# A change to a kernel

A Trainium2 kernel in raw Bass for eight cores. Each change is traced through the code before it is run; then its result is given, and at the end why.

## The inputs

From the reference program:

~~~python
D_MODEL = 2048
BATCH = 1
SEQ = 512
DEPTH = 1
D_A = D_MODEL // 2
D_B = D_MODEL // 2
A_HEADS = 8
A_EXPAND = D_A // A_HEADS
A_DV = D_A // A_HEADS
A_CHUNK = 64
B_HEADS = 16
B_KV_HEADS = 4
B_GROUP = B_HEADS // B_KV_HEADS
B_HEAD_DIM = D_B // B_HEADS
KV_DIM = B_KV_HEADS * B_HEAD_DIM
CMP_BLOCK = 32
CMP_STRIDE = 16
CMP_HIDDEN = 256
SLC_BLOCK = 64
SLC_TOP_N = 16
SLC_WEIGHTS = (1.0, 2.0, 2.0, 2.0, 1.0)
WINDOW = 512
Q_BLOCK = 128
ROPE_THETA = 500000.0
ROPE_DIM = B_HEAD_DIM // 4
D_FF = ((8 * D_MODEL // 3 + 255) // 256) * 256
EPS = 1e-6
NEG_INF = -1e30
FORCE_BONUS = 1e4
IN_SPLITS = (D_A, D_A, D_A, D_A, D_B, KV_DIM, KV_DIM, KV_DIM, KV_DIM, KV_DIM, KV_DIM, 3 * B_HEADS, D_MODEL, D_MODEL)
IN_COLS = 4 * D_A + D_B + 6 * KV_DIM + 3 * B_HEADS + 2 * D_MODEL
kernel_name = "hgrn2_nsa_parallel_hybrid_block"
_drawn_inputs = setup_inputs
def setup_inputs(seed: int = 0) -> dict:
    key = jax.random.key(seed)
    ks = jax.random.split(key, 32)
    L = DEPTH
    def nrm(k, shape, scale):
        return jax.random.normal(k, shape, jnp.float32) * scale
    def gain(k, shape):
        return 1.0 + 0.1 * jax.random.normal(k, shape, jnp.float32)
    flat = CMP_BLOCK * B_HEAD_DIM
    return {
        "x": nrm(ks[0], (BATCH, SEQ, D_MODEL), 1.0),
        "pre_mix_g": gain(ks[1], (L, D_MODEL)),
        "w_in": nrm(ks[2], (L, D_MODEL, IN_COLS), D_MODEL ** -0.5),
        "lb_table": nrm(ks[3], (L + 1, D_A), 0.5),
        "a_norm_g": gain(ks[4], (L, D_A)),
        "cmp_pe_k": nrm(ks[5], (L, CMP_BLOCK, B_HEAD_DIM), 0.1),
        "cmp_w1_k": nrm(ks[6], (L, flat, CMP_HIDDEN), flat ** -0.5),
        "cmp_b1_k": nrm(ks[7], (L, CMP_HIDDEN), 0.01),
        "cmp_w2_k": nrm(ks[8], (L, CMP_HIDDEN, B_HEAD_DIM), CMP_HIDDEN ** -0.5),
        "cmp_b2_k": nrm(ks[9], (L, B_HEAD_DIM), 0.01),
        "cmp_pe_v": nrm(ks[10], (L, CMP_BLOCK, B_HEAD_DIM), 0.1),
        "cmp_w1_v": nrm(ks[11], (L, flat, CMP_HIDDEN), flat ** -0.5),
        "cmp_b1_v": nrm(ks[12], (L, CMP_HIDDEN), 0.01),
        "cmp_w2_v": nrm(ks[13], (L, CMP_HIDDEN, B_HEAD_DIM), CMP_HIDDEN ** -0.5),
        "cmp_b2_v": nrm(ks[14], (L, B_HEAD_DIM), 0.01),
        "w_proj_a": nrm(ks[15], (L, D_A, D_MODEL), D_A ** -0.5),
        "w_proj_b": nrm(ks[16], (L, D_B, D_MODEL), D_B ** -0.5),
        "w_out": nrm(ks[17], (L, D_MODEL, D_MODEL), D_MODEL ** -0.5),
        "post_mix_g": gain(ks[18], (L, D_MODEL)),
        "pre_ffn_g": gain(ks[19], (L, D_MODEL)),
        "w_gate": nrm(ks[20], (L, D_MODEL, D_FF), D_MODEL ** -0.5),
        "w_up": nrm(ks[21], (L, D_MODEL, D_FF), D_MODEL ** -0.5),
        "w_down": nrm(ks[22], (L, D_FF, D_MODEL), D_FF ** -0.5),
        "post_ffn_g": gain(ks[23], (L, D_MODEL)),
    }
def setup_inputs(seed=0):
    import zlib
    import numpy as np
    out = dict(_drawn_inputs(seed))
    spreads = {}
    factors = {'cmp_pe_k': 8.0, 'cmp_b1_k': 64.0, 'cmp_b2_k': 200.0, 'cmp_b1_v': 8.0, 'cmp_b2_v': 8.0}
    for name, (base, spread) in spreads.items():
        noise = np.random.default_rng([zlib.crc32(name.encode()), seed]).standard_normal(out[name].shape)
        drawn = base * np.exp(spread * noise) if base else spread * noise
        out[name] = __import__('jax').numpy.asarray(drawn.astype(out[name].dtype))
    for name, factor in factors.items():
        out[name] = (out[name] * factor).astype(out[name].dtype)
    return out
~~~

## The kernel

This version passes the check below. Parts that the changes do not touch are left out, as marked.

~~~python
from contextlib import ExitStack
import numpy as np
import concourse.bass as bass
from concourse import mybir
F32 = mybir.dt.float32
F32R = mybir.dt.float32r
BF16 = mybir.dt.bfloat16
U32 = mybir.dt.uint32
ALU = mybir.AluOpType
ACT = mybir.ActivationFunctionType
AX = mybir.AxisListType
CORES = 8
P = 128
T = 512
OWN = T // CORES
PAST = T - OWN
D = 2048
DT = D // P
FF = 5632
FT = FF // P
FB = FF // 512
NT = T // P
HEADS = 8
KV = 4
DH = 64
PAIRS = 8
NC = 32
CB = 31
LEVELS = 7
EPS = 1e-6
NEG = -1e30
KB = 1024
UNIT = 1024
# ... lines 34 to 42 stand in the diff
    ("F1", ("sg0", "sg1"), (2, 2, 2, 2, 2, 2, 2, 2)),
    ("K", ("qb0", "qb1"), (2, 2, 2, 2, 2, 2, 2, 2)),
    ("V", ("ma0", "ma1", "ma2", "ma3", "mb0", "mb1", "mb2", "mb3"), (4, 4, 4, 4, 4, 4, 4, 4)),
    ("I0", (), (2, 2, 2, 2, 2, 2, 2, 2)),
    ("I1", (), (2, 2, 2, 2, 2, 2, 2, 2)),
)
ROUND_NAMES = [r[0] for r in ROUNDS]
FILLERS = ["pb0", "pb1", "pb2", "pb3"]
OWN_BANK = {b: 4 - (n + 1) % 2 for n, b in enumerate(FILLERS)}
OWN_BLOCKS = [b for r in ROUNDS for b in r[1] if b[:2] != "w1"] + FILLERS
LATE = ["pa0", "pa1", "pa2", "pa3"]
NEXT_X = ((2,), (3,), (4, 5), (6,), (7,))
FEATURE = ("C", "F0", "F1", "K")
def n_units(name):
    if name[:2] in ("w1", "pa", "pb"):
        return 4
    return FT // 2 if name[0] == "d" else 8
def weight_stream():
    stream, rest = [], []
    for name, own, between in ROUNDS:
        rest += [(b, q) for b in own for q in range(n_units(b))]
# ... lines 64 to 68 left out
    order = FILLERS + LATE + [f"o{j}" for j in range(4)]
    for j in range(FB):
        order += [f"g{j}", f"u{j}"]
    order += [f"d{j}" for j in range(4)]
    for b in order:
        stream += [(b, q) for q in range(n_units(b))]
# ... lines 75 to 82 stand in the diff
    places = {}
    for n, b in enumerate(OWN_BLOCKS):
        end = AT[b, n_units(b) - 1]
        after = [s for s in STREAM[end + 1:] if s[0] in ROUND_NAMES]
# ... lines 87 to 90 left out
        else:
            places[(OWN_BLOCKS + LATE)[n + 1], 2, 0] = b
# ... lines 93 to 95 left out
STEPS = 2 * PAIRS
# ... lines 97 to 99 left out
SPREAD_AT = [("o0", q, 0) for q in (4, 5, 6, 7)] + [("g3", q, 0) for q in (4, 5, 6, 7)]
LAST_SCORE, LAST_VALUE = ("I0", 7), ("I1", 1)
LAST_OWN_X = ("mb3", 7)
# ... lines 103 to 105 left out
def step_of(name, q, s):
    if name in ("I0", "I1"):
        return 16 * int(name[1]) + 2 * q + s
    return None
def hybrid_block(nc, w, x_t, x_own, w_gate, vecs, consts, mask, rope_k, pe, w2, b2, g_post, g_postf, out):
    with ExitStack() as ctx:
        def sem(name):
            return ctx.enter_context(nc.semaphore(name))
# ... lines 114 to 120 stand in the diff
        XH = at("x_hi", [P, DT, T], F32R, 48)
        XL = at("x_lo", [P, DT, T], F32R, 80)
        XO = at("own_x_parts", [P, DT, P], F32R, 112)
        small_at = [120 * KB]
        def small(name, shape, dt=F32):
# ... lines 126 to 128 left out
            assert small_at[0] <= int(Z_AT * KB)
# ... lines 130 to 132 left out
        cmaskb = small("cmp_mask_bf", [P, PAIRS, NC], BF16)
# ... lines 134 to 137 left out
        lbt = small("lb_tmp", [P, 3, HEADS])
        lb = small("lb", [P, HEADS])
        olb = small("one_minus_lb", [P, HEADS])
# ... lines 141 to 163 left out
        def z(name, shape, dt, kb):
            return at(name, shape, dt, Z_AT + kb)
# ... lines 166 to 175 left out
        SM = z("merge_gates", [P, 2, 4, 4, OWN], F32, 0)
# ... lines 177 to 182 left out
        KD = [z("cmp_in_k", [P, KV, T + 2], F32, 28), z("cmp_in_v", [P, KV, T + 2], F32, 36.25)]
# ... lines 184 to 192 left out
        LP = z("prefix", [P, HEADS, OWN], F32, 34)
        KF = z("k_own", [P, HEADS, OWN], F32, 36)
        LX = z("suffix", [P, HEADS, OWN], F32, 38)
# ... lines 196 to 199 left out
        EB = z("decay_all", [P, HEADS, OWN], F32, 42)
        KDT = z("k_rest_by_token", [P, HEADS, NT, P], F32, 12)
        ATT = z("att", [P, HEADS, OWN], F32, 72)
        IT = z("in_by_token", [P, 2, NT, T], F32, 28)
        ST = z("state", [P, HEADS, P], F32, 52)
# ... lines 205 to 211 stand in the diff
        QL = z("q_lo", [P, 2 * PAIRS, OWN], F32R, 68)
        KH = z("keys_hi", [P, T], F32R, 4)
        KS = [z("keys_hi_over_lo", [P, KV, T], F32R, 28), z("keys_lo_over_hi", [P, KV, T], F32R, 44)]
        Vb = z("values", [P, NT, 2, KV, DH], F32, 52)
        PB = [z(f"probs{i}", [P, T], F32, 36 + 2 * i) for i in range(3)]
        PT = [z("probs_t0", [P, NT, P], F32, 42), z("probs_t1", [P, NT, P], F32, 60)]
# ... lines 218 to 238 stand in the diff
        x_in = [sem(f"x_in{i}") for i in range(8)]
        landed = [sem(f"unit_landed{r}") for r in range(RAW_BASE)] + x_in
        wg_in, mask_in_s = sem("wg_in"), sem("mask_landed")
        landed += [wg_in, mask_in_s]
        landed += [sem(f"unit_landed{r}") for r in range(len(landed), RAW_BASE + RAW_MORE)]
        hi_ready, lo_ready, unit_done, bank_done = sem("hi_ready"), sem("lo_ready"), sem("unit_done"), sem("bank_done")
        vec_in, con_in, cmp_in, kcs_in = (sem(n) for n in ("vec_in", "con_in", "cmp_in", "kcs_in"))
        half_summed = sem("half_summed")
        const_ok, x_hi, x_lo, xo_ready, sq_done, ssum_ready, sums_done, std_ready, rstd_ready = (sem(n) for n in (
            "const_ok", "x_hi_ready", "x_lo_ready", "xo_ready", "sq_done", "ssum_ready", "sums_done", "std_ready", "rstd_ready"))
        rdiag_ready, rrow_done, rrow_ready = sem("rdiag_ready"), sem("rrow_done"), sem("rrow_ready")
        lb_shifted, lb_exp, lb_ready = sem("lb_shifted"), sem("lb_exp"), sem("lb_ready")
        parts_hi, parts_lo = sem("parts_hi_ready"), sem("parts_lo_ready")
        glog_done, glog_out, glog_dup, gates_ready = (sem(n) for n in ("glog_done", "glog_out", "glog_dup", "gates_ready"))
        pre_taken, own_taken, own_roped, turn_done, turn_taken = (sem(n) for n in (
            "pre_taken", "own_taken", "own_roped", "turn_done", "turn_taken"))
        hidden_out, hidden_turned = sem("hidden_out"), sem("hidden_turned")
        kd_ready, kd_in, blocks_ready, gelu_done, w2_done, cmp_biased, crot_done, kc_ready, vct_done, vc_ready = (
            sem(n) for n in ("kd_ready", "kd_in", "blocks_ready", "gelu_done", "w2_done",
                             "cmp_biased", "crot_done", "kc_ready", "vct_done", "vc_ready"))
        f_taken, sig_done, kd_done, kdt_done, kdt_ready = (sem(n) for n in (
            "f_taken", "sig_done", "kd_done", "kd_turned", "kdt_ready"))
        own_f, ln_done, px_ready, dec_done, qk_ready, lev_done, att_taken, eb_ready, qe_ready = (sem(n) for n in (
            "own_f_ready", "ln_done", "px_ready", "dec_done", "qk_ready", "lev_done", "att_taken", "eb_ready", "qe_ready"))
        krot_done, k_ready, ks_ready = sem("krot_done"), sem("k_ready"), sem("keys_parts_ready")
# ... lines 264 to 280 stand in the diff
        slot_of, before, use_of = [], [], []
# ... lines 282 to 288 stand in the diff
        for u in range(len(STREAM)):
# ... lines 290 to 297 stand in the diff
            before.append(last.get(r))
            uses[r] = uses.get(r, 1 if RAW_BASE <= r < RAW_BASE + 10 else 0) + 1
            use_of.append(uses[r])
            last[r] = u
        def wait_split(engine, u):
            engine.wait_ge(lo_ready, SPLIT_NO[u] + 1)
# ... lines 304 to 314 left out
        def tiles4(t):
            return t.rearrange("p (a b) -> p a b", a=4)
# ... lines 317 to 389 left out
        def _(pe_):
            def mm(o, l, r, start, stop):
                return nc.tensor.matmul(o, l, r, start=start, stop=stop, skip_group_check=True)
# ... lines 393 to 399 left out
            def turn(name):
                n = OWN_BLOCKS.index(name)
                turn_slot()
                src = ob[n % 2]
# ... lines 404 to 494 left out
            def side(name, q, s):
# ... lines 496 to 583 left out
                if here == ("pb1", 1, 0):
# ... lines 585 to 587 left out
                    for h in range(HEADS):
                        o = ps[:, 7, h * OWN:(h + 1) * OWN]
                        mm(o, ST[:, h, :], QA[:, h, :], True, False)
                        done = mm(o, IT[DH:P, h // 4, NT - 1, (h % 4) * P:(h % 4 + 1) * P], ATT[DH:P, h, :], False, True)
# ... lines 592 to 620 left out
                if here == ("g0", 0, 0):
                    sum_out(3)
                    pe_.wait_ge(late_out, 4)
                    keep_warm(1, 8)
                    for c in range(4):
                        pe_.wait_ge(h_ready, c + 1)
                        if c == 0:
                            pe_.wait_ge(late_taken, 4)
# ... lines 629 to 632 left out
                        o.then_inc(ht_done, 1)
            def turn_late(n):
                pe_.wait_ge(late_out, n + 1)
                if n == 1:
                    pe_.wait_ge(own_taken, len(OWN_BLOCKS))
                if n >= 2:
                    pe_.wait_ge(late_taken, n - 1)
                for c in range(4):
                    o = mm(ps[:, 2 + n % 2, c * OWN:(c + 1) * OWN], ob[n % 2][:, c * P:(c + 1) * P], sum_halves, True, True)
                o.then_inc(late_turned, 1)
            def spread_gain(n):
                if n < 4:
# ... lines 645 to 651 stand in the diff
                row, cols = (GP, GPF)[n // 4], slice(n % 4 * T, (n % 4 + 1) * T)
                mm(ps[0:OWN, n // 4 * 2 + n % 2, :], ones[0:1, 0:OWN], row[0:1, cols], True, True).then_inc(gain_spread, 1)
            def sum_out(j):
                pe_.wait_ge(o_out, j + 1)
                if j == 0:
                    pe_.wait_ge(oa_ready, 1)
                if j >= 2:
                    pe_.wait_ge(o_sq, j - 1)
                    pe_.wait_ge(o_gained, j - 1)
                mm(ps[0:OWN, 6 + j % 2, :], sum_halves, ob[j % 2][:], True, True).then_inc(o_summed, 1)
            def turn_gate(j):
                pe_.wait_ge(gate_out, j + 1)
                if j < 2:
                    pe_.wait_ge(o_sq, 4)
                    pe_.wait_ge(o_gained, 4)
                else:
                    pe_.wait_ge(hid_ready, j - 1)
                for c in range(4):
                    o = mm(ps[:, 6 + j % 2, c * OWN:(c + 1) * OWN], og[j % 2][:, c * P:(c + 1) * P], sum_halves, True, True)
                o.then_inc(gate_turned, 1)
            def turn_up(j):
                pe_.wait_ge(up_out, j + 1)
# ... lines 674 to 683 left out
            def all_tokens(u, name, q):
                hi_w, lo_w = whi[SPLIT_NO[u] % SPLIT_RING], low[slot_of[u]]
                rnd = ROUND_NAMES.index(name)
                if (name, q) == ("C", 0):
                    for part, (w, x) in enumerate(((hi_w, XH), (hi_w, XL), (lo_w, XH))):
# ... lines 689 to 695 left out
                        for k in range(2):
                            for c in range(4):
                                done = mm(ps[:, c, :], w[:, k * T + c * P:k * T + (c + 1) * P], x[:, k, :], part + k == 0, False)
                    done.then_inc(unit_done, 1)
                    return
                for j in range(2):
# ... lines 702 to 707 left out
                    for c in range(4):
# ... lines 709 to 711 left out
                        if name in FEATURE:
                            ws = slice(j * T + c * P, j * T + (c + 1) * P)
                            mm(o, hi_w[:, ws], XH[:, k, :], k == 0, False)
                            mm(o, hi_w[:, ws], XL[:, k, :], False, False)
                            done = mm(o, lo_w[:, ws], XH[:, k, :], False, k == DT - 1)
                        else:
                            ws, tok = slice(j * T, (j + 1) * T), slice(c * P, (c + 1) * P)
                            mm(o, XH[:, k, tok], hi_w[:, ws], k == 0, False)
                            mm(o, XH[:, k, tok], lo_w[:, ws], False, False)
                            done = mm(o, XL[:, k, tok], hi_w[:, ws], False, k == DT - 1)
                        if k == DT - 1 and c < 3:
                            done.then_inc(bank_done, 1)
# ... lines 724 to 743 stand in the diff
                wait_split(pe_, u)
                if q == 0:
                    pe_.wait_ge(parts_lo, PARTS.index("cmp0") + x + 1)
# ... lines 747 to 749 left out
                for jl in range(4):
                    j = 4 * q + jl
                    ws = slice(2 * P * jl, 2 * P * (jl + 1))
                    hi, lo = (t[x][:, j].rearrange("p a b -> p (a b)") for t in (RH, RL))
                    mm(o, hi, hi_w[:, ws], j == 0, False)
                    mm(o, hi, lo_w[:, ws], False, False)
                    done = mm(o, lo, hi_w[:, ws], False, j == 15)
                done.then_inc(unit_done, 1)
            pe_.wait_ge(const_ok, 1)
            keep_warm(7, 16)
            for u, (name, q) in enumerate(STREAM):
                if name in ROUND_NAMES:
                    all_tokens(u, name, q)
                elif name in OWN_BLOCKS:
                    n = OWN_BLOCKS.index(name)
                    if name == "qa0":
                        pe_.wait_ge(xo_ready, q + 1)
                    if q == 0:
                        if name in OWN_BANK:
                            pe_.wait_ge(pre_taken, 28)
# ... lines 770 to 788 stand in the diff
                        pe_.wait_ge(turn_taken, turns[0])
# ... lines 790 to 806 stand in the diff
                        elif j == 1:
                            pe_.wait_ge(o_out, 4)
                        else:
# ... lines 810 to 818 stand in the diff
                        if j == 0:
                            pe_.wait_ge(gate_out, FB)
                        elif j == 1:
                            pe_.wait_ge(up_out, FB)
# ... lines 823 to 833 stand in the diff
            act_fn = nc.scalar.activation
            def load_root():
                act_fn(root_warm[:], zero[:], ACT.Sqrt)
            def split_hi(n):
# ... lines 838 to 840 left out
                r = slot_of[u]
                if n >= SPLIT_RING:
                    act.wait_ge(unit_done, SPLIT_UNITS[n - SPLIT_RING] + 1)
                act.wait_ge(landed[r], 16 * use_of[u])
                act_fn(whi[n % SPLIT_RING][:], raw[r][:], ACT.Copy).then_inc(hi_ready, 1)
# ... lines 846 to 914 left out
            def take_hidden(x):
                act.wait_ge(unit_done, AT[("w1k", "w1v")[x], 3] + 1)
                if x:
                    act.wait_ge(hidden_turned, 1)
                act_fn(CH[:], ps[0:KV * CB, 6 + x, 0:2 * P], ACT.Copy).then_inc(hidden_out, 1)
# ... lines 920 to 932 left out
            def norm_square(src, n, j, done, summed):
                act.wait_ge(summed, j + 1)
                act_fn(junk[:], src, ACT.Square, accum_out=ssq[:, n, j:j + 1]).then_inc(done, 1)
                act.drain()
# ... lines 937 to 945 stand in the diff
                    for g in NEXT_X[q]:
                        round_x(g)
                if here == ("C", 5):
                    act.wait_ge(wg_in, 16)
                    act_fn(wgs[:, :, 0], wgf[:], ACT.Copy).then_inc(parts_hi, 1)
# ... lines 951 to 953 left out
                if here in (("pb1", 0), ("o2", 0), ("d0", 4)):
# ... lines 955 to 961 left out
                if here == ("C", 7):
                    act.wait_ge(rrow_done, 1)
                    act_fn(RSTD[:], ps[:, 6, :], ACT.Copy).then_inc(rrow_ready, 1)
# ... lines 965 to 1012 left out
                if here == ("V", 6):
                    turned()
                    prob_turn[-1] = turns[0]
                    act_fn(flat(PCT[:, 0:4, :]), ps[0:NC, 5, :], ACT.Copy)
                    act_fn(flat(PCT[:, 4:8, :]), ps[0:NC, 7, :], ACT.Copy).then_inc(turn_taken, 1)
# ... lines 1018 to 1030 left out
                    else:
                        round_keys(int(what[1]))
                if here == ("I1", 2):
# ... lines 1034 to 1041 stand in the diff
                    act_fn(flat(ST[:, 4 * half:4 * half + 4, :]), ps[:, 6 + half, :], ACT.Copy).then_inc(st_ready, 1)
                if here == ("pb1", 1):
                    act.wait_ge(ro_done, 1)
                    act_fn(OSQ[:], ps[:, 7, :], ACT.Square).then_inc(osq_ready, 1)
# ... lines 1046 to 1053 stand in the diff
                    act.wait_ge(turn_done, turn_no[OWN_BLOCKS[n - 2 if n < 2 else -1]])
# ... lines 1055 to 1064 stand in the diff
                    act.wait_ge(gain_spread, n + 1)
                    act_fn(row[:, cols], ps[0:OWN, n // 4 * 2 + n % 2, :], ACT.Copy).then_inc(gain_ready, 1)
                if name[0] == "o" and q == 2 and name != "o0":
                    j = int(name[1]) - 1
                    norm_square(ps[0:OWN, 6 + j % 2, :], 0, j, o_sq, o_summed)
                if name[0] == "o" and q == 7:
                    j = int(name[1])
                    act.wait_ge(unit_done, AT[name, 7] + 1)
                    if j < 2:
                        act.wait_ge(late_turned, 3 + j)
                    else:
                        act.wait_ge(o_summed, j - 1)
                    act_fn(ob[j % 2][:], ps[:, 4 + j % 2, :], ACT.Copy).then_inc(o_out, 1)
# ... lines 1078 to 1087 stand in the diff
                    norm_root(1)
                    act.wait_ge(rh_half, 5)
                    act_fn(rh[DH:P, :], rn[0:OWN, 1:2], ACT.Copy)
                    act_fn(rh[0:DH, :], rn[0:OWN, 1:2], ACT.Copy).then_inc(rh_ready, 1)
                if name[0] == "g" and q == 7:
                    j = int(name[1:])
                    act.wait_ge(unit_done, AT[name, 7] + 1)
                    if j < 2:
                        act.wait_ge(o_summed, 3 + j)
                        act.wait_ge(rh_ready, 1)
                    else:
                        act.wait_ge(gate_turned, j - 1)
                    act_fn(og[j % 2][:], ps[:, 4 * (j % 2), :], ACT.Identity, scale=rh[:]).then_inc(gate_out, 1)
                if name[0] == "u" and q == 3:
                    j = int(name[1:])
                    act.wait_ge(gate_turned, j + 1)
# ... lines 1104 to 1113 stand in the diff
                if name[0] == "d" and q == FT // 2 - 1:
                    j = int(name[1])
                    act.wait_ge(unit_done, AT[name, q] + 1)
                    if j < 2:
                        act.wait_ge(gate_turned, FB - 1 + (1 - j))
                        act.wait_ge(gate_turned, FB)
                    else:
                        act.wait_ge(d_summed, j - 1)
                    act_fn(ob[j % 2][:], ps[:, j % 2, :], ACT.Copy).then_inc(d_out, 1)
# ... lines 1123 to 1131 left out
            for u, (name, q) in enumerate(STREAM):
                if not DIRECT[u]:
                    split_hi(SPLIT_NO[u] + LEAD)
# ... lines 1135 to 1138 left out
        def _(dve):
            tt, ts, stt = nc.vector.tensor_tensor, nc.vector.tensor_scalar, nc.vector.scalar_tensor_tensor
            MUL, ADD, SUB, MAX = ALU.mult, ALU.add, ALU.subtract, ALU.max
            def then():
                dve.drain()
# ... lines 1144 to 1153 left out
            def lo_part(dst, src, hi, ready, n, done):
                dve.wait_ge(ready, n)
                tt(dst, src, hi.bitcast(F32), SUB).then_inc(done, 1)
# ... lines 1157 to 1170 left out
            def blocks(x):
                dve.wait_ge(kd_in, 64)
                dve.wait_ge(cmp_in, 48)
                for kv in range(KV):
                    for jh in range(2):
                        src = KD[x][:, kv, 1 + 16 * jh:1 + 16 * jh + 16 * CB].rearrange("p (n s) -> p s n", s=16)[:, 0:16:2, :]
# ... lines 1177 to 1262 left out
            def side(name, q):
# ... lines 1264 to 1319 left out
                if here == ("F1", 0):
                    dve.wait_ge(crot_done, 1)
                    c, s = (con[0:DH, k:k + NC].unsqueeze(1).to_broadcast([DH, KV, NC]) for k in (K_CC, K_SC))
                    bank = ps[0:DH, 6, 384:T].rearrange("p (a b) -> p a b", a=KV)
# ... lines 1324 to 1371 left out
                if name == "V" and 1 <= q <= 4:
# ... lines 1373 to 1376 left out
                    bank = ps[:, 7, :]
# ... lines 1378 to 1387 left out
                if here == ("V", 5):
# ... lines 1389 to 1401 left out
                    tt(PC[:], PC[:], csum[:].unsqueeze(2).to_broadcast([P, PAIRS, NC]), MUL).then_inc(pc_ready, 1)
                for s in range(2):
                    k = step_of(name, q, s)
                    if k is not None:
# ... lines 1406 to 1409 left out
                        if 0 <= k - VALUE_LAG < STEPS and (k - VALUE_LAG) % 2:
                            hp = (k - VALUE_LAG) // 2
                            dve.wait_ge(v_done, 2 * hp + 2)
                            dve.tensor_copy(OBF[:, hp, :], ps[:, 7, 0:OWN]).then_inc(o_ready, 1)
                if here in SPLIT_AT:
                    what = SPLIT_AT[here]
                    if what == "q":
                        for half in range(2):
                            dve.wait_ge(cs_done, 1)
                            dve.wait_ge(parts_hi, PARTS.index("q") + 1)
                            v = slice(8 * half, 8 * half + 8)
                            o = tt(QL[:, v, :], QT[:, v, :], QH[half][:].bitcast(F32), SUB)
                        o.then_inc(parts_lo, 1)
# ... lines 1423 to 1430 stand in the diff
                    dve.wait_ge(osq_ready, 1)
                    gain = vec[:, V_AN:V_AN + HEADS].unsqueeze(2).to_broadcast([P, HEADS, OWN])
                    tt(OAF[:], tiles8(ps[:, 7, :]), gain, MUL)
                    then()
                    tt(OAF[:], OAF[:], SGA[:], MUL)
                if here == ("pb1", 3):
                    dve.wait_ge(ostd_ready, 1)
                    dve.reciprocal(ors[:], ors[:])
                    then()
                    for c in range(4):
                        ts(OD[:, c], ident, ors[:, c:c + 1], None, MUL).then_inc(rdiag_ready, 1)
# ... lines 1442 to 1463 stand in the diff
                    dve.wait_ge(o_sq, 4)
                    nc.vector.tensor_reduce(tot[:, 0:1], ssq[:, 0, :], AX.X, ADD).then_inc(tot_ready, 1)
                    gain_out(3)
                    dve.wait_ge(nstd_ready, 1)
                    dve.reciprocal(rn[0:OWN, 0:1], tot[:, 0:1])
                    dve.wait_ge(gp_in, 32)
                    then()
                    for c in range(4):
                        v = H[:, c * T:(c + 1) * T]
# ... lines 1473 to 1484 stand in the diff
                    dve.wait_ge(nstd_ready, 2)
                    dve.reciprocal(rn[0:OWN, 1:2], tot[:, 1:2]).then_inc(rh_half, 1)
                if name[0] == "u" and q == 7:
                    j = int(name[1:])
                    dve.wait_ge(unit_done, AT[name, 7] + 1)
                    dve.wait_ge(rh_ready, 1)
                    if j >= 2:
                        dve.wait_ge(up_turned, j - 1)
                    ts(ou[j % 2][:], ps[:, 4 * (j % 2) + 1, :], rh[:], None, MUL).then_inc(up_out, 1)
                if q == 2 and (here == ("d0", 2) or (name[0] == "g" and name != "g0")):
# ... lines 1495 to 1506 stand in the diff
            def gain_out(j):
                dve.wait_ge(o_sq, j + 1)
                dve.wait_ge(gain_ready, j + 1)
                tt(H[:, j * T:(j + 1) * T], ps[0:OWN, 6 + j % 2, :], GP[:, j * T:(j + 1) * T], MUL).then_inc(o_gained, 1)
# ... lines 1511 to 1524 left out
            for u, (name, q) in enumerate(STREAM):
                if not DIRECT[u]:
                    split_lo(SPLIT_NO[u] + LEAD)
# ... lines 1528 to 1613 left out
    for core in range(CORES):
# ... lines 1615 to 1632 left out
~~~

## The check

Each version is built for the chip and then run in the instruction-level simulator with its race detector on. The run must end, and the outputs must be finite and agree with the reference within bounds. A version can fail by a data race, a semaphore race, a deadlock, NaN or inf, wrong values, a read of memory that it has not written, or a refusal by the build. The simulator fills memory that was never written with NaN and refuses most reads of bytes that still belong to an earlier tile. The race detector takes semaphore waits and drains, with what follows from them, as order. Queue order serves between TensorE's matmuls and transposes, except in the row-tile case below; on another engine it does not order a compute instruction's write after an earlier compute instruction's read, whatever the distance. It also counts as data races, when nothing orders them, two engines on one PSUM bank and 32-partition quadrant, reads included; two matmuls from different row tiles of one tiling mode into one bank and quadrant; and two Pool instructions in which different Q7 cores both read or both write the same 16 partitions, the cores being counted from each operand's start partition. A wait on an engine's compute instruction covers its earlier compute instructions. Most reads of SBUF or PSUM bytes last written under another tensor's name are refused, padding included.

## Change 1, to the kernel above

~~~diff
--- before.py
+++ after.py
@@ -34,9 +34,8 @@
 SPLIT_RING = 4
 LEAD = SPLIT_RING - 1
 RAW_BASE = 12 - SPLIT_RING
-RAW_MORE = 23
+RAW_MORE = 27
 Z_AT = 129.8125
-DIRECT_EVERY = 8
 ROUNDS = (
     ("C", ("qa0",), (0, 0, 1, 1, 1, 1, 2, 2)),
     ("F0", ("qa1", "w1k", "w1v"), (2, 2, 2, 2, 2, 2, 2, 2)),
@@ -75,8 +74,8 @@
     return stream
 STREAM = weight_stream()
 AT = {s: u for u, s in enumerate(STREAM)}
-FIRST_LATE = AT["I1", 7] + 1
-DIRECT = [u >= FIRST_LATE and (u - FIRST_LATE) % DIRECT_EVERY == 2 for u in range(len(STREAM))]
+FIRST_LATE = AT["pb0", 0]
+DIRECT = [u >= FIRST_LATE for u in range(len(STREAM))]
 SPLIT_UNITS = [u for u in range(len(STREAM)) if not DIRECT[u]]
 SPLIT_NO = {u: n for n, u in enumerate(SPLIT_UNITS)}
 def turn_places():
@@ -114,7 +113,7 @@
         base = 16512
         def at(name, shape, dt, kb):
             return nc.alloc_sbuf_tensor_at(name, shape, dt, offset=base + int(kb * KB))
-        slot_at = [4 * (SPLIT_RING + r) for r in range(RAW_BASE)] + [48 + 4 * r for r in range(18)] + [121, Z_AT + 44, Z_AT + 48, Z_AT + 68, Z_AT + 74]
+        slot_at = [4 * (SPLIT_RING + r) for r in range(RAW_BASE)] + [48 + 4 * r for r in range(18)] + [121, Z_AT + 44, Z_AT + 48, Z_AT + 68, Z_AT + 74, 0, 4, 8, 12]
         raw = [at(f"w_raw{r}", [P, UNIT], F32, kb) for r, kb in enumerate(slot_at)]
         low = [at(f"w_lo{r}", [P, UNIT], F32R, kb) for r, kb in enumerate(slot_at)]
         whi = [at(f"w_hi{r}", [P, UNIT], F32R, 4 * r) for r in range(SPLIT_RING)]
@@ -205,7 +204,6 @@
         OSQ = z("o_sq", [P, T], F32, 60)
         OD = z("o_rstd_diagonal", [P, 4, P], F32, 18)
         OAF = z("oa", [P, HEADS, OWN], F32, 16)
-        OAS = z("oa_parts", [P, HEADS, P], F32R, 52)
         kcs = z("rope_k", [P, 2, T], F32, 52)
         Kb = z("keys", [P, KV, T], F32, 44)
         QH = [z("q_hi_first", [P, PAIRS, OWN], F32R, 76), z("q_hi_second", [P, PAIRS, OWN], F32R, 6)]
@@ -218,21 +216,17 @@
         PC = z("probs_cmp", [P, PAIRS, NC], F32, 40)
         PCT = z("probs_cmp_t", [NC, PAIRS, P], F32, 72)
         OBF = z("ob", [P, PAIRS, OWN], F32, 66)
-        OBS = z("ob_parts", [P, PAIRS, P], F32R, 56)
         YB = z("gated_b", [P, 4, 4, OWN], F32, 12)
-        MF = z("merged", [P, 2, 4, OWN], F32, 16)
-        MS = z("merged_parts", [P, DT, P], F32R, 20)
+        MS = z("merged", [P, DT, OWN], F32, 20)
         XR = z("x_own", [OWN, D], F32, 28)
         GP = z("g_post", [OWN, D], F32, 36)
         H = z("h", [OWN, D], F32, 56)
         GPF = z("g_postf", [OWN, D], F32, 0)
-        XF = z("h_parts", [P, DT, P], F32R, 64)
-        HGF = z("h_gained", [P, 2, 4, OWN], F32, 28)
-        HS = z("hidden_parts", [P, FT, P], F32R, 12)
+        XF = z("h_gained", [P, DT, OWN], F32, 64)
+        HS = z("hidden", [P, FT, OWN], F32, 12)
         og = [ob[0], ob[1]]
         ou = [z(f"up_out{i}", [P, T], F32, 36 + 2 * i) for i in range(2)]
         SL = z("silu", [P, 2, 4 * OWN], F32, 40)
-        HF = z("hidden", [P, 2, 4 * OWN], F32, 42)
         junk = z("junk", [OWN, T], F32, 54)
         Y = z("y", [OWN, D], F32, 36)
         ps = ctx.enter_context(nc.psum_tensor("ps", [P, 8, T], F32))
@@ -264,17 +258,17 @@
         cs_done, cmax_ready, cexp_done, pc_ready = (sem(n) for n in ("cs_done", "cmax_ready", "cexp_done", "pc_ready"))
         s_done, max_ready, exp_done, p_ready, v_done, o_ready, v_ready = (sem(n) for n in (
             "s_done", "max_ready", "exp_done", "p_ready", "v_done", "o_ready", "v_ready"))
-        ob_hi, ob_lo, st_done, st_ready, it_ready, ro_done, osq_ready, omean_done, ostd_ready, oa_ready, oa_hi, oa_lo = (
-            sem(n) for n in ("ob_hi_ready", "ob_lo_ready", "st_done", "st_ready", "it_ready", "ro_done", "osq_ready",
-                             "omean_done", "ostd_ready", "oa_ready", "oa_hi_ready", "oa_lo_ready"))
-        late_out, late_turned, late_taken, m_ready, m_hi, m_lo = (sem(n) for n in (
-            "late_out", "late_turned", "late_taken", "m_ready", "m_hi_ready", "m_lo_ready"))
+        st_done, st_ready, it_ready, ro_done, osq_ready, omean_done, ostd_ready, oa_ready = (
+            sem(n) for n in ("st_done", "st_ready", "it_ready", "ro_done", "osq_ready",
+                             "omean_done", "ostd_ready", "oa_ready"))
+        late_out, late_turned, late_taken, m_ready = (sem(n) for n in (
+            "late_out", "late_turned", "late_taken", "m_ready"))
         gp_in, gpf_in, gain_spread, gain_ready = sem("gp_and_x_in"), sem("gpf_in"), sem("gain_spread"), sem("gain_ready")
-        o_out, o_summed, o_sq, o_gained, tot_ready, nstd_ready, h_ready, ht_done, hg_ready, h_hi, h_lo, rh_half, rh_ready = (
+        o_out, o_summed, o_sq, o_gained, tot_ready, nstd_ready, h_ready, ht_done, hg_ready, rh_half, rh_ready = (
             sem(n) for n in ("o_out", "o_summed", "o_sq", "o_gained", "tot_ready", "nstd_ready", "h_ready", "ht_done",
-                             "hg_ready", "h_hi_ready", "h_lo_ready", "rh_half", "rh_ready"))
-        gate_out, up_out, gate_turned, up_turned, silu_done, hid_ready, hid_hi, hid_lo = (sem(n) for n in (
-            "gate_out", "up_out", "gate_turned", "up_turned", "silu_done", "hid_ready", "hid_hi_ready", "hid_lo_ready"))
+                             "hg_ready", "rh_half", "rh_ready"))
+        gate_out, up_out, gate_turned, up_turned, silu_done, hid_ready = (sem(n) for n in (
+            "gate_out", "up_out", "gate_turned", "up_turned", "silu_done", "hid_ready"))
         d_out, d_summed, d_sq, d_gained, y_ready, stored = (sem(n) for n in (
             "d_out", "d_summed", "d_sq", "d_gained", "y_ready", "stored"))
         block = ctx.enter_context(nc.Block())
@@ -282,7 +276,8 @@
         last, uses = {}, {}
         ring = list(range(RAW_BASE))
         freed = {AT["I1", q]: [RAW_BASE + q, RAW_BASE + 8 + q] for q in range(8)}
-        for reader, slots in ((LAST_OWN_X, (16, 17)), (LAST_SCORE, (18, 19, 20, 21)), (LAST_VALUE, (22,))):
+        for reader, slots in ((LAST_OWN_X, (16, 17)), (LAST_SCORE, (18, 19, 20, 21)), (LAST_VALUE, (22,)),
+                              (LAST_OWN_X, (23, 24, 25, 26))):
             freed[AT[reader]] = [RAW_BASE + r for r in slots] + freed.get(AT[reader], [])
         freed_by = {r: reader for reader, slots in freed.items() for r in slots}
         added = 0
@@ -290,8 +285,6 @@
             slots = freed.pop(u - RAW_BASE - added, [])
             ring = slots + ring
             added += len(slots)
-            if u == AT["g0", 0]:
-                ring.remove(RAW_BASE + 21)
             r = ring.pop(0)
             ring.append(r)
             slot_of.append(r)
@@ -645,7 +638,7 @@
                     pe_.wait_ge(late_out, 4)
                     pe_.wait_ge(gp_in, 32)
                 else:
-                    pe_.wait_ge(h_lo, 4)
+                    pe_.wait_ge(hg_ready, 4)
                     pe_.wait_ge(gpf_in, 16)
                 if n % 4 >= 2:
                     pe_.wait_ge(gain_ready, n - 1)
@@ -724,20 +717,21 @@
                 done.then_inc(unit_done, 1)
             def own_tokens(u, name, q, parts, bank, last_q):
                 side(name, q, 0)
-                if DIRECT[u]:
-                    pe_.wait_ge(landed[slot_of[u]], 16 * use_of[u])
-                else:
-                    wait_split(pe_, u)
+                wait_split(pe_, u)
                 for j in range(2):
                     ws = slice(j * T, (j + 1) * T)
                     k = 2 * q + j
                     end = q == last_q and j == 1
-                    if DIRECT[u]:
-                        done = mm(ps[:, bank, :], parts[:, k, :].bitcast(F32), raw[slot_of[u]][:, ws], k == 0, end)
-                    else:
-                        hi_w, lo_w = whi[SPLIT_NO[u] % SPLIT_RING], low[slot_of[u]]
-                        mm(ps[:, bank, :], parts[:, k, :], hi_w[:, ws], k == 0, False)
-                        done = mm(ps[:, bank, :], parts[:, k, :], lo_w[:, ws], False, end)
+                    hi_w, lo_w = whi[SPLIT_NO[u] % SPLIT_RING], low[slot_of[u]]
+                    mm(ps[:, bank, :], parts[:, k, :], hi_w[:, ws], k == 0, False)
+                    done = mm(ps[:, bank, :], parts[:, k, :], lo_w[:, ws], False, end)
+                done.then_inc(unit_done, 1)
+            def own_whole(u, name, q, tokens, bank, last_q):
+                side(name, q, 0)
+                pe_.wait_ge(landed[slot_of[u]], 16 * use_of[u])
+                for j in range(2):
+                    done = mm(ps[OWN * j:OWN * (j + 1), bank, :], tokens[:, 2 * q + j, :],
+                              raw[slot_of[u]][:, j * T:(j + 1) * T], q == 0, q == last_q)
                 done.then_inc(unit_done, 1)
             def hidden_cmp(u, x, q):
                 hi_w, lo_w = whi[SPLIT_NO[u] % SPLIT_RING], low[slot_of[u]]
@@ -770,19 +764,22 @@
                             pe_.wait_ge(own_taken, n - 1)
                         else:
                             pe_.wait_ge(own_taken, n)
-                    if name == "pb0" and q == 0:
-                        pe_.wait_ge(ob_lo, 1)
-                    own_tokens(u, name, q, OBS if name[:2] == "pb" else XO, OWN_BANK.get(name, 4), n_units(name) - 1)
+                    if name[:2] == "pb":
+                        if name == "pb0" and q == 0:
+                            pe_.wait_ge(o_ready, PAIRS)
+                        own_whole(u, name, q, OBF, OWN_BANK[name], 3)
+                    else:
+                        own_tokens(u, name, q, XO, 4, 7)
                 elif name in ("w1k", "w1v"):
                     hidden_cmp(u, ("w1k", "w1v").index(name), q)
                 elif name in LATE:
                     n = LATE.index(name)
                     if name == "pa0" and q == 0:
                         pe_.wait_ge(pre_taken, 28)
-                        pe_.wait_ge(oa_lo, 1)
+                        pe_.wait_ge(oa_ready, 1)
                     if q == 0 and n >= 2:
                         pe_.wait_ge(late_out, n - 1)
-                    own_tokens(u, name, q, OAS, n % 2, 3)
+                    own_whole(u, name, q, OAF, n % 2, 3)
                 elif name[0] == "o":
                     j = int(name[1])
                     if j == 0 and q == 0:
@@ -790,17 +787,15 @@
                         pe_.wait_ge(own_taken, len(OWN_BLOCKS))
                     if j >= 2 and q == 0:
                         pe_.wait_ge(o_out, j - 1)
-                    if j == 0 and q % 2 == 0 and q < 6:
-                        pe_.wait_ge(m_lo, q // 2 + 1)
-                    if j == 0 and q == 6:
-                        pe_.wait_ge(m_lo, 4)
-                    own_tokens(u, name, q, MS, 4 + j % 2, 7)
+                    if j == 0 and q % 2 == 0:
+                        pe_.wait_ge(m_ready, q // 2 + 1)
+                    own_whole(u, name, q, MS, 4 + j % 2, 7)
                 elif name[0] in "gu":
                     j = int(name[1:])
                     if name == "g0" and q == 0:
                         side(name, 0, 0)
                     if j == 0 and name[0] == "g" and q % 2 == 0:
-                        pe_.wait_ge(h_lo, q // 2 + 1)
+                        pe_.wait_ge(hg_ready, q // 2 + 1)
                     if q == 0:
                         if j == 0:
                             pe_.wait_ge(late_out, 4)
@@ -810,9 +805,9 @@
                             pe_.wait_ge(gate_out if name[0] == "g" else up_out, j - 1)
                     bank = 4 * (j % 2) + (name[0] == "u")
                     if (name, q) == ("g0", 0):
-                        own_tokens(u, "first", q, XF, bank, 7)
+                        own_whole(u, "first", q, XF, bank, 7)
                     else:
-                        own_tokens(u, name, q, XF, bank, 7)
+                        own_whole(u, name, q, XF, bank, 7)
                 else:
                     j = int(name[1])
                     if q == 0:
@@ -823,11 +818,9 @@
                         else:
                             pe_.wait_ge(d_out, j - 1)
                     own_wait = min(q // 2 + 1, FB)
-                    if j == 0 and q % 2 == 0 and own_wait < FB:
-                        pe_.wait_ge(hid_lo, own_wait)
-                    if j == 0 and q == 20:
-                        pe_.wait_ge(hid_lo, FB)
-                    own_tokens(u, name, q, HS, j % 2, FT // 2 - 1)
+                    if j == 0 and q % 2 == 0:
+                        pe_.wait_ge(hid_ready, own_wait)
+                    own_whole(u, name, q, HS, j % 2, FT // 2 - 1)
             sum_down(3)
         @block.scalar
         def _(act):
@@ -937,9 +930,6 @@
             def norm_root(n):
                 act.wait_ge(tot_ready, n + 1)
                 act_fn(tot[:, n:n + 1], tot[:, n:n + 1], ACT.Sqrt, bias=eps[0:OWN, 0:1], scale=1.0 / D).then_inc(nstd_ready, 1)
-            def hi_part(dst, src, ready, n, done):
-                act.wait_ge(ready, n)
-                act_fn(dst, src, ACT.Copy).then_inc(done, 1)
             def side(name, q):
                 here = (name, q)
                 if name == "C" and q <= 4:
@@ -1034,8 +1024,6 @@
                     act.drain()
                     for m in (SM[:, 0], SM[:, 1, 0:2]):
                         act_fn(m, m, ACT.Sigmoid)
-                if here == ("I1", 3):
-                    hi_part(OBS[:, :, 0:OWN], OBF[:], o_ready, PAIRS, ob_hi)
                 if here in (("pb0", 0), ("pb0", 2)):
                     half = q // 2
                     act.wait_ge(st_done, half + 1)
@@ -1046,8 +1034,6 @@
                 if here == ("pb1", 3):
                     act.wait_ge(omean_done, 1)
                     act_fn(ors[:], ps[:, 6, 0:4], ACT.Sqrt, bias=eps[:, 0:1], scale=1.0 / P).then_inc(ostd_ready, 1)
-                if here == ("pb2", 3):
-                    hi_part(OAS[:, :, 0:OWN], OAF[:], oa_ready, 1, oa_hi)
                 if name in LATE and q == 3:
                     n = LATE.index(name)
                     act.wait_ge(unit_done, AT[name, 3] + 1)
@@ -1055,10 +1041,6 @@
                     if n >= 2:
                         act.wait_ge(late_turned, n - 1)
                     act_fn(ob[n % 2][:], ps[:, n % 2, :], ACT.Copy).then_inc(late_out, 1)
-                if q == 3 and (name in LATE[1:] or name == "o0"):
-                    j = LATE.index(name) - 1 if name != "o0" else 3
-                    act.wait_ge(m_ready, j + 1)
-                    act_fn(MS[:, 4 * j:4 * j + 4, 0:OWN], MF[:, j % 2], ACT.Copy).then_inc(m_hi, 1)
                 if (name, q, 0) in SPREAD_AT:
                     n = SPREAD_AT.index((name, q, 0))
                     row, cols = (GP, GPF)[n // 4], slice(n % 4 * T, (n % 4 + 1) * T)
@@ -1078,10 +1060,9 @@
                 if here == ("g0", 0):
                     norm_square(ps[0:OWN, 7, :], 0, 3, o_sq, o_summed)
                     norm_root(0)
-                    for c in range(4):
-                        hi_part(XF[:, 4 * c:4 * c + 4, 0:OWN], HGF[:, c % 2], hg_ready, c + 1, h_hi)
                 if name == "g0" and 2 <= q <= 5:
                     c = q - 2
+                    act.wait_ge(h_ready, c + 1)
                     act_fn(junk[:], H[:, c * T:(c + 1) * T], ACT.Square, accum_out=ssq[:, 1, c:c + 1]).then_inc(rh_half, 1)
                     act.drain()
                 if here == ("g0", 6):
@@ -1104,10 +1085,6 @@
                     if j >= 2:
                         act.wait_ge(hid_ready, j - 1)
                     act_fn(SL[:, j % 2, :], ps[:, 6 + j % 2, 0:4 * OWN], ACT.Silu).then_inc(silu_done, 1)
-                if here == ("d0", 3) or (name[0] == "g" and name != "g0" and q == 3):
-                    j = int(name[1:]) - 1 if name[0] == "g" else FB - 1
-                    act.wait_ge(hid_ready, j + 1)
-                    act_fn(HS[:, 4 * j:4 * j + 4, 0:OWN], tiles4(HF[:, j % 2, :]), ACT.Copy).then_inc(hid_hi, 1)
                 if name[0] == "d" and q == 2 and name != "d0":
                     j = int(name[1]) - 1
                     norm_square(ps[0:OWN, 2 + j % 2, :], 2, j, d_sq, d_summed)
@@ -1423,8 +1400,6 @@
                     else:
                         v = Kb[:, int(what[1]), :]
                         lo_part(v, v, KH[:], parts_hi, PARTS.index(what) + 1, parts_lo)
-                if here == ("I1", 3):
-                    lo_part(OBS[:, :, OWN:P], OBF[:], OBS[:, :, 0:OWN], ob_hi, 1, ob_lo)
                 if here in (("I0", 7), ("I1", 7)):
                     take_in(int(name[1]))
                 if here == ("pb1", 2):
@@ -1442,22 +1417,16 @@
                 if here == ("pb2", 2):
                     dve.wait_ge(rrow_done, 2)
                     tt(OAF[:], OAF[:], tiles8(ps[:, 6, :]), MUL).then_inc(oa_ready, 1)
-                if here == ("pb3", 0):
-                    lo_part(OAS[:, :, OWN:P], OAF[:], OAS[:, :, 0:OWN], oa_hi, 1, oa_lo)
                 if here == ("pa1", 0):
                     dve.wait_ge(turn_taken, all_turns)
                     tt(YB[:], YB[:], SM[:, 1], MUL)
                 if q == 2 and (name in LATE[1:] or name == "o0"):
                     j = LATE.index(name) - 1 if name != "o0" else 3
                     dve.wait_ge(late_turned, j + 1)
-                    if j >= 2:
-                        dve.wait_ge(m_lo, j - 1)
-                    tt(MF[:, j % 2], tiles4(ps[:, 2 + j % 2, 0:4 * OWN]), SM[:, 0, j], MUL).then_inc(late_taken, 1)
-                    then()
-                    tt(MF[:, j % 2], MF[:, j % 2], YB[:, j], ADD).then_inc(m_ready, 1)
-                if q == 3 and (name in LATE[1:] or name == "o0"):
-                    j = LATE.index(name) - 1 if name != "o0" else 3
-                    lo_part(MS[:, 4 * j:4 * j + 4, OWN:P], MF[:, j % 2], MS[:, 4 * j:4 * j + 4, 0:OWN], m_hi, j + 1, m_lo)
+                    m = MS[:, 4 * j:4 * j + 4, :]
+                    tt(m, tiles4(ps[:, 2 + j % 2, 0:4 * OWN]), SM[:, 0, j], MUL).then_inc(late_taken, 1)
+                    then()
+                    tt(m, m, YB[:, j], ADD).then_inc(m_ready, 1)
                 if name[0] == "o" and q == 2 and name != "o0":
                     gain_out(int(name[1]) - 1)
                 if here == ("g0", 0):
@@ -1473,12 +1442,8 @@
                         stt(v, v, rn[0:OWN, 0:1], XR[:, c * T:(c + 1) * T], MUL, ADD).then_inc(h_ready, 1)
                     for c in range(4):
                         dve.wait_ge(ht_done, c + 1)
-                        if c >= 2:
-                            dve.wait_ge(h_lo, c - 1)
                         g2 = vec[:, V_PREF + 4 * c:V_PREF + 4 * c + 4].unsqueeze(2).to_broadcast([P, 4, OWN])
-                        tt(HGF[:, c % 2], tiles4(ps[:, 2 + c, 0:4 * OWN]), g2, MUL).then_inc(hg_ready, 1)
-                        then()
-                        lo_part(XF[:, 4 * c:4 * c + 4, OWN:P], HGF[:, c % 2], XF[:, 4 * c:4 * c + 4, 0:OWN], h_hi, c + 1, h_lo)
+                        tt(XF[:, 4 * c:4 * c + 4, :], tiles4(ps[:, 2 + c, 0:4 * OWN]), g2, MUL).then_inc(hg_ready, 1)
                 if here == ("g0", 6):
                     dve.wait_ge(rh_half, 4)
                     nc.vector.tensor_reduce(tot[:, 1:2], ssq[:, 1, :], AX.X, ADD).then_inc(tot_ready, 1)
@@ -1495,12 +1460,7 @@
                     j = int(name[1:]) - 1 if name[0] == "g" else FB - 1
                     dve.wait_ge(up_turned, j + 1)
                     dve.wait_ge(silu_done, j + 1)
-                    if j >= 2:
-                        dve.wait_ge(hid_lo, j - 1)
-                    tt(HF[:, j % 2, :], SL[:, j % 2, :], ps[:, 6 + j % 2, 4 * OWN:8 * OWN], MUL).then_inc(hid_ready, 1)
-                if here == ("d0", 3) or (name[0] == "g" and name != "g0" and q == 3):
-                    j = int(name[1:]) - 1 if name[0] == "g" else FB - 1
-                    lo_part(HS[:, 4 * j:4 * j + 4, OWN:P], tiles4(HF[:, j % 2, :]), HS[:, 4 * j:4 * j + 4, 0:OWN], hid_hi, j + 1, hid_lo)
+                    tt(HS[:, 4 * j:4 * j + 4, :], tiles4(SL[:, j % 2, :]), tiles4(ps[:, 6 + j % 2, 4 * OWN:8 * OWN]), MUL).then_inc(hid_ready, 1)
                 if name[0] == "d" and q == 2 and name != "d0":
                     gain_down(int(name[1]) - 1)
             all_turns = len(OWN_BLOCKS) + 1 + STEPS
~~~

### Trace

1. The diff, hunk by hunk.
- `RAW_MORE` becomes 27 and `DIRECT_EVERY` goes. `FIRST_LATE = AT["pb0", 0]`, and every later unit is `DIRECT`.
- `slot_at` gains 0, 4, 8, 12, the bytes of `whi`.
- Buffers: `OAS`, `OBS`, `MF`, `HGF`, `HF` go; `MS`, `XF`, `HS` become F32 with OWN columns.
- Ten hi/lo semaphores go.
- Ring: slots +23..+26 are freed by `LAST_OWN_X`; the `ring.remove` at g0 goes.
- PE: `own_tokens` loses its direct branch. New `own_whole` writes two 64-partition halves of a bank. Waits move to `o_ready`, `oa_ready`, `m_ready`, `hg_ready`, `hid_ready`.
- ACT: the hi copies go; a wait on `h_ready` is added.
- DVE: the lo parts go; results are written straight into `MS`, `XF`, `HS`.

2. Slot counts. `slot_at` holds 8 + 18 + 5 + 4 = 35 entries, and RAW_BASE + RAW_MORE = 8 + 27 = 35. `landed` holds 8 + 8 + 2 = 18, then `range(18, 35)` adds 17. New slots are 31..34; `uses.get(r, 1 if RAW_BASE <= r < RAW_BASE + 10 else 0)` gives 0 prior uses, so the first wait is 16. Ten semaphores leave and four arrive. This closes.

3. Which units are split? The rounds' own units are consumed exactly: C 8/8, F0 16/16, F1 16/16, K 16/16, and V's 64 over 32 + 16 + 16. So mb3 belongs to I1 and pb0 heads `order`. `FIRST_LATE` at pb0 leaves all of mb3 split, matching `own_tokens` with `XO`. At the last split units, `split_hi(SPLIT_NO[u] + LEAD)` asks for a number past the list; its guard would be in lines 838 to 840, left out. The old stream ended on split units or close to them, so the same overrun existed there; nothing printed shows a new case.

4. Can a DMA land in `whi` while it is read? `freed[AT[LAST_OWN_X]]` becomes [31, 32, 33, 34, 24, 25]. The pop key is `u - RAW_BASE - added`; adding n slots moves it back by n, then it rises by one per unit, so no key is skipped. `freed_by` names mb3,7 as the reader of 31..34, and the DMA's own wait is left out. mb3,7 is the last split unit, so its `unit_done` follows all PE reads of `whi`. PE's `wait_split` puts the DVE reads, and the ACT writes behind them, before it. No later ACT write of `whi` exists. The bytes are then written and read as `raw`.

5. Slot RAW_BASE+21 sits at Z 68..72. Old `XF` was 8 KiB, 64..72, hence the removal. New `XF` is 16 × 64 × 4 = 4096 bytes, 64..68. `H` is 56..64. The slot may stay in the ring.

6. `own_whole` arithmetic. For q = 0, j = 0 the output is partitions 0..63 from `tokens[:, 0]`, j = 1 is 64..127 from `tokens[:, 1]`; both have start True. The Trainium skill's PSUM page has `first_mm` clear only the quadrants written, so j = 1 does not clear j = 0's bits. Both use all 128 rows, so there are no different row tiles; the two column tiles hold disjoint partitions. Last q is 3 for pa/pb (k 6, 7 of 8), 7 for o/g/u (k 14, 15), and 21 for d (k 42, 43). Even k sum in the lower half and odd k in the upper; the later products with `sum_halves` add the halves, where they used to add hi and lo token rows. Operands are F32 on both sides, with 64 stationary columns and 512 moving. The evacuation waits for `unit_done` on the j = 1 matmul, which covers j = 0.

7. `OBF` (2 KiB, 66..68) now lives through pb3. PE waits `o_ready` for PAIRS = 8, one increment per `hp`. That wait stands before `side`, so PE's state writes to bank 7 still follow DVE's reads of that bank. Among the printed tensors written in the meantime are `ST` 52..56, `OSQ` 60..62, `IT` 28..44, slots 68 and 74. The next writer is `XF`, behind `ht_done`, which follows the pb matmuls on PE. Some tensor definitions are left out; no overlap shows.

8. `OAF` (16..18) now lives through pa3. Old `MF` overlaid 16..18, but it is gone. `OD` is 18..20, `YB` 12..16, `MS` 20..24. pa0 waits `oa_ready` 1, incremented by the final multiply at pb2,2. `HS` reaches 16 only with j = 4, well after pa3. No overlap.

9. `MS`. DVE multiplies into chunk j, increments `late_taken`, drains by `then()`, adds `YB`, increments `m_ready`. The drain also serves the read of `YB` scaled at pa1,0. o0 at q = 0, 2, 4, 6 waits for 1, 2, 3, 4; chunk j holds k 4j..4j+3, which are units 2j and 2j+1. The fourth increment comes at DVE's o0,2 and needs `late_turned` 4; the old PE wait at q = 6 needed that same turn, so no new cycle appears. The old bytes of `KDT` are read by PE before `late_turned`.

10. `XF`. Does ACT still follow the writes to `H`? The removed `hi_part` waited on `hg_ready`; the new `act.wait_ge(h_ready, c + 1)` precedes each Square of chunk c. `junk` and `ssq` have drains between. g0 waits `hg_ready` 1..4 at q = 0, 2, 4, 6, matching chunks. Bank 2 + c is read by the `hg_ready` multiply, so `spread_gain` in banks 2 and 3 after `hg_ready` 4 is ordered, and g1 in bank 4 follows g0,6 on PE.

11. `HS` is 44 × 256 = 11264 bytes, 12..23. Chunk 0 lands on `YB`, which DVE read. Is that write-after-read ordered, DVE's queue giving no order? The read increments `m_ready`, PE waits 4 at o0,6, and DVE later waits `up_turned` from PE. Closed. Chunks 8 to 10 fall on `MS`, read by PE in o0..o3, also before `up_turned`.

12. d0 waits `hid_ready` min(q//2 + 1, 11): 1 at q = 0, 10 at q = 18, 11 at q = 20. Increments come at g1..g10 and d0,2, one each. The eleventh needs `up_turned` 11, whose turn preceded the same q = 20 wait before. The multiply has one PSUM input and matching [P, 4, 64] views. `SL` reuse keeps `act.wait_ge(hid_ready, j - 1)`: j = 2 needs 1, the read of its buffer.

13. `Y` (36..44) lands on `SL` (40..42) in chunk 2. DVE's last read of `SL` increments `hid_ready` 11, PE waits it at d0,20, and `d_out` and `d_summed` lead back to DVE. `HF` is gone from 42..44. Ordered.

14. The riskiest new access is the DMA into the `whi` bytes, closed by `LAST_OWN_X` as its reader; next is the longer life of `OBF` and `OAF`, closed by the printed offsets. What is left open lies in omitted lines: the split guards, the DMA's use of `freed_by`, some tensor places, and the builder's handling of a 64-partition output at partition 64. The values should be no less exact, with F32 operands replacing split products. The forecast is a pass.

Verdict before the run: it passes the check (chance of passing: 83 in 100).

### Result

The version passed the check.

## Why change 1 passed

A near version failed with a data race:

~~~text
RaceCondition: Single-core race (core 0)
WRITE(h_226) without proper synchronization with prior op READ(h_226) which is Activation instruction #351, but this WRITE is only synchronized with Activation instructions through #350.
Prior Instruction I-6476 : ACT Activation out=[dt.float32@junk_233_set:[[512, 64], [1, 512]], dt.float32@square_sums_151_set+4:[[12, 64], [1, 1]]] in=[dt.float32@h_226_set:[[2048, 64], [1, 512]], 0, 1, 0] func=ActivationFunctionType.Square  update:S[rh_half]++1
[cut]
~~~

From that version to this one:

~~~diff
--- before.py
+++ after.py
@@ -1063,4 +1063,5 @@
                 if name == "g0" and 2 <= q <= 5:
                     c = q - 2
+                    act.wait_ge(h_ready, c + 1)
                     act_fn(junk[:], H[:, c * T:(c + 1) * T], ACT.Square, accum_out=ssq[:, 1, c:c + 1]).then_inc(rh_half, 1)
                     act.drain()
~~~

The place where the near version broke is ScalarE's square sum of `H` at g0. VectorE rewrites each chunk with `stt(v, v, ...)...then_inc(h_ready, 1)` after waiting for `nstd_ready` 1. The old `hi_part(..., hg_ready, c + 1, h_hi)` held ScalarE until the turned `H` chunks had come back, so every Square followed those writes. Change 1 removes that loop and puts `act.wait_ge(h_ready, c + 1)` in front of each Square, in the hunk that drops it.

The near version lacks only that line. Its message names the read: the destination `square_sums_151_set+4` is `ssq[:, 1, 0:1]`, so the Square is chunk c = 0, Activation #351. It read `h_226` before a write that was ordered only after #350. The writer is not named; likely it is the `stt` of chunk 0, and #350 the Sqrt of `norm_root(0)` that raises `nstd_ready`.

The deciding rule comes from the message and from the Trainium skill's overview page: engines run independently, and without a semaphore between them nothing orders two engines' accesses to the same memory. With the line, c = 0 waits for `h_ready` 1, and c = 3 for 4.

On a chip. No chip run of this version is shown, and a pass in the simulator leaves that open.

The trace in hindsight. Step 10 decided it: it saw that the wait on `hg_ready` went with `hi_part`, and closed the read of `H` with the new wait. The near version's race confirms that this line is needed. Steps 3, 4 and 7 rest partly on left-out lines: the split guards, the DMA's use of `freed_by`, whether mb3,7 or I1,7 is the last split unit, and some tensor places. The pass settles those doubts, and the 64-partition output at partition 64, for the build and the simulator only. Step 14 ranks the DMA into the `whi` bytes as riskiest; no run of a version without that protection is printed.

To carry over. When a removed copy step carried a semaphore wait, list the later reads on the same engine that relied on it, and check that each still stands behind a wait that covers the producer.
